# A change to a kernel

A Trainium2 kernel in raw Bass. Each change is traced through the code before it is run; then its result is given, and at the end why.

## The inputs

From the reference program:

~~~python
D_MODEL = 1024
BATCH = 1
SEQ = 512
DEPTH = 1
CHUNK = 64
N_MEM = 256
EPS = 1e-6
NEG_INF = -1e30
N_NORMS = 6
BRANCH_DIM = D_MODEL // 2
N_BRANCH = 3
HEAD_DIM = 64
A_Q_HEADS = BRANCH_DIM // HEAD_DIM
A_KV_HEADS = 2
A_GROUP = A_Q_HEADS // A_KV_HEADS
A_Q_DIM = A_Q_HEADS * HEAD_DIM
A_KV_DIM = A_KV_HEADS * HEAD_DIM
WINDOW = 128
WINDOW_CHUNKS = WINDOW // CHUNK
ATT_BLOCK = 128
SGU_CHUNK = 128
SGU_GROUPS = 4
SGU_DIM = BRANCH_DIM
SGU_GROUP_DIM = SGU_DIM // SGU_GROUPS
POOL_WINDOWS = (2, 4, 8, 16)
POOL_GROUPS = 4
POOL_DIM = BRANCH_DIM
POOL_GROUP_DIM = POOL_DIM // POOL_GROUPS
IN_SIZES = (A_Q_DIM, A_KV_DIM, A_KV_DIM, SGU_DIM, SGU_DIM, POOL_DIM, N_BRANCH * D_MODEL)
IN_DIM = A_Q_DIM + 2 * A_KV_DIM + 2 * SGU_DIM + POOL_DIM + N_BRANCH * D_MODEL
MEM_HEADS = 4
MEM_HEAD_DIM = 128
MEM_DIM = MEM_HEADS * MEM_HEAD_DIM
D_FF = 4 * D_MODEL
MLA_HEADS = 8
MLA_Q_RANK = 384
MLA_KV_RANK = 256
MLA_NOPE_DIM = 64
MLA_ROPE_DIM = 32
MLA_V_DIM = 64
FOX_HEADS = 8
def setup_inputs(seed=0):
    out = dict(first_inputs(seed))
    for name, value in second_inputs(seed + 1).items():
        if name != "x":
            out[name + "_2"] = value
    return out
def setup_inputs(seed=0):
    import zlib
    import numpy as np
    out = dict(_drawn_inputs(seed))
    spreads = {}
    factors = {'attn_sinks': 8.0,
     'b_ada_2': 8.0,
     'norm1_g_2': 8.0,
     'mla_qa_g_2': 8.0,
     'mla_kva_g_2': 8.0,
     'w_uq_2': 4.902,
     'mla_q_g_2': 8.0,
     'mla_k_g_2': 8.0,
     'fox_q_g_2': 8.0,
     'fox_k_g_2': 8.0,
     'b_f_2': 4.184,
     'norm2_g_2': 8.0}
    for name, (base, spread) in spreads.items():
        noise = np.random.default_rng([zlib.crc32(name.encode()), seed]).standard_normal(out[name].shape)
        drawn = base * np.exp(spread * noise) if base else spread * noise
        out[name] = __import__('jax').numpy.asarray(drawn.astype(out[name].dtype))
    for name, factor in factors.items():
        out[name] = (out[name] * factor).astype(out[name].dtype)
    return out
~~~

## The kernel

This version passes the check below. Parts that the changes do not touch are left out, as marked.

~~~python
import math
from contextlib import ExitStack
import numpy as np
import concourse.bass as bass
from concourse import mybir
F32 = mybir.dt.float32
U32 = mybir.dt.uint32
I32 = mybir.dt.int32
ALU = mybir.AluOpType
ACT = mybir.ActivationFunctionType
AX_X = mybir.AxisListType.X
ds = bass.ds
P = 128
SEQ = 512
NT = SEQ // P
D = 1024
KB = D // P
N_MEM = 256
EPS = 1e-6
FAR = 1e30
FF_BLOCKS = 32
CH = 1024
RING = 4
TOPK = 16
HEADS = 8
N_KEYS = 128
QK = 96
ROPE_HALF = 16
POOL_PAD = 16
UG = 4
ROWS_PER_TILE = HEADS * TOPK
PER_HEAD = TOPK // UG
AHEAD = 14
W_RING = 24
QUERY_GROUPS = 2 * (HEADS - 1)
COLS = {}
_at = 0
for _name, _n in (("c", 8), ("g0", 8), ("g1", 8), ("g2", 8), ("g3", 8), ("g4", 8), ("g5", 8),
                  ("g_mem", 8), ("pool_scale", 4), ("qa_g", 3), ("kva_g", 2), ("norm1_g", 8)):
    COLS[_name] = slice(_at, _at + _n)
    _at += _n
N_COLS = _at
ROWS = {}
_at = 0
for _name, _n in (("sinks", 8), ("b_f", 8), ("mla_q_g", QK), ("mla_k_g", QK), ("fox_q_g", 64), ("fox_k_g", 64)):
    ROWS[_name] = slice(_at, _at + _n)
    _at += _n
N_ROWS = _at
CST = {"ident": slice(0, 128), "mask_band": slice(128, 384), "mask_causal": slice(384, 896),
       "iota16": slice(896, 912), "inv_freq": slice(912, 928)}
N_CST = 928
STREAM = (("sgu_v", 4), ("pool_c", 4), ("sgu_u", 4), ("kv_mem_k", 4), ("kv_mem_v", 4), ("v_attn", 1), ("q_attn", 4), ("k_attn", 1), ("gate0", 8), ("branch0", 4), ("gate1", 8), ("branch1", 4), ("gate2", 8), ("branch2", 4),
          ("out", 8), ("q_mem", 4), ("o_mem", 4), ("up", 32), ("down", 32),
          ("cq_ckv", 5), ("misc", 1), ("fox_q", 4), ("fox_k", 4), ("fox_v", 4), ("ukv", 2), ("uq", 3), ("o2", 8), ("pq", 16))
N_CHUNKS = sum(n for _, n in STREAM)
LIN_MOD_COLS = 27 + 8 + 48 + 8 + 4 + 8 + 32 + 8 + 1
MAGIC = 12582912.0
TWO_PI_A = 6.28125
TWO_PI_B = 0.0019350051879882812
TWO_PI_C = 2 * math.pi - TWO_PI_A - TWO_PI_B
class Steps:
    def __init__(self, eng, own):
        self.eng, self.own, self.count, self.loop = eng, own, {}, None
    def value(self, sem):
        n = self.count.get(sem.name, 0)
        if self.loop is not None and sem.name in self.loop[1]:
            reg, per, base = self.loop
            return reg * per[sem.name] + n
        return n
    def tell(self, ins, sem, by=1):
        self.count[sem.name] = self.count.get(sem.name, 0) + by
        ins.then_inc(sem, by)
    def __call__(self, ins, sem=None):
        sem = self.own if sem is None else sem
        self.tell(ins, sem)
        self.eng.wait_ge(sem, self.value(sem))
    def enter(self, reg, per):
        self.loop = (reg, {s.name: k for s, k in per}, dict(self.count))
    def leave(self, iterations):
        _, per, base = self.loop
        for name, k in per.items():
            assert self.count[name] - base.get(name, 0) == k, (name, self.count[name], base.get(name, 0), k)
            self.count[name] = base.get(name, 0) + k * iterations
        self.loop = None
# ... lines 85 to 102 left out
def build(nc, T, out):
    plan = attention_plan()
    with ExitStack() as ctx:
        def sb(name, shape, dt=F32):
            return ctx.enter_context(nc.sbuf_tensor(name, shape, dt))
        def sem(name):
            return ctx.enter_context(nc.semaphore(name))
        main = sb("main", [P, 4 * 4096 + 20480])
        def region(lo, *shape):
            n = int(np.prod(shape))
            v = main[:, lo:lo + n]
            if len(shape) == 2:
                return v.rearrange("p (a b) -> p a b", a=shape[0])
            if len(shape) == 3:
                return v.rearrange("p (a b c) -> p a b c", a=shape[0], b=shape[1])
            return v
        X0, H0, Z0, S0, A0 = 0, 4096, 8192, 12288, 16384
# ... lines 120 to 152 left out
        q_tok = region(H0, NT, HEADS, QK)
        cqT = region(A0 + 4096, 5, SEQ)
        fqT = region(A0 + 8192, 4, SEQ)
        fkT = region(A0 + 10240, 4, SEQ)
        f_row = region(A0 + 12288, HEADS, SEQ)
        v_mla = region(A0 + 16384, NT, 512)
        v_fox = region(A0 + 18432, NT, 512)
        fq_tok = region(Z0, NT, 512)
        fk_tok = region(Z0 + 2048, NT, 512)
        sq_tok = region(S0, NT, HEADS * QK)
        rope_tmp = region(S0 + 3072, 1024)
        oT = region(H0, KB, SEQ)
        u_rows = region(A0, 2 * UG, D)
        v_rows = region(A0 + 8192, 2 * UG, D)
        x_tok = region(A0 + 16384, NT, D)
        h2_tok = region(S0, NT, D)
        h2T = region(Z0, KB, SEQ)
        qpT = region(X0, 2 * HEADS, SEQ)
        ring = sb("ring", [P, RING, CH])
        ada_ring = sb("ada_ring", [P, 2, CH])
        sub_keys = ada_ring[:, :, :].rearrange("p a b -> p (a b)").rearrange("p (k n) -> p k n", n=N_KEYS)
        mod = sb("mod", [P, 6, D])
        scores = [mod[:, 0:2, :].rearrange("p a b -> p (a b)"), ring[:, 0:2, :].rearrange("p a b -> p (a b)")]
        onehot = sb("onehot", [P, 2 * TOPK * TOPK])
        cols = sb("cols", [P, N_COLS])
        rows = sb("rows", [P, N_ROWS])
# ... lines 179 to 190 left out
        sink_e = sb("sink_e", [P, 2, HEADS])
        ident = cst[:, CST["ident"]]
        cand = cst[:, CST["mask_band"]]
        small = sb("small", [P, 580])
        def sm(lo, n):
            return small[:, lo:lo + n]
# ... lines 197 to 207 left out
        fq_col = sm(548, 32).rearrange("p (t h) -> p t h", t=NT)
        pos_i = sb("pos_i", [P, NT], I32)
        f_cum = diag[0:HEADS, :, :].rearrange("p a b -> p (a b)")
        f_log = mod[0:HEADS, 0, 0:512]
        psum = [ctx.enter_context(nc.psum_tensor(f"bank{i}", [P, 512], F32)) for i in range(8)]
        names = ("consts_in cols_in rows_in x_in mem_in sgu_in ada_b_in pos_in sub_in sel_in gn2_in "
                 "w_used lin_ready lin_evacuated sq_ready sumsq_ready std_ready diag_ready rbc_ready h_ready mem_ready "
                 "ones_ready acc_zero sig_c x_ready silu_ready v_sq_ready vstd_ready vs_ready wsp_ready yb_ready pooled_ready "
                 "pads_zero merged_ready hid_ready ada_used mod_ready cqn_ready "
                 "s_ready neg_ready p_ready pt_ready pt_copied av_done o_normed ot_ready ot_copied sink_arg sink_exp "
                 "fl_arg fl_exp fl_ready f_cum_ready trig_arg trig_ready gain_ready tok_sq tok_ss tok_std tok_ready "
                 "h2_sq h2_std h2_ready x2_ready sc_ready sc_copied top_arg top_exp "
                 "u_used gl_ready w_ready dg_ready v_used y_ready y_added stored "
                 "pe_own act_own dve_own pool_own").split()
        S = {n: sem(n) for n in names}
        w_landed = [sem(f"w_landed{i}") for i in range(RING)]
        ada_landed = [sem(f"ada_landed{i}") for i in range(2)]
        u_landed = [sem(f"u_landed{i}") for i in range(2 * UG)]
        v_landed = [sem(f"v_landed{i}") for i in range(2 * UG)]
        idx = sb("idx", [P, NT, ROWS_PER_TILE], U32)
        gate_w = sb("gate_w", [P, 2, ROWS_PER_TILE])
        top_v = sm(0, 2 * TOPK)
        top_i = sb("top_i", [P, 2 * TOPK], U32)
        top_if = sm(32, 2 * TOPK)
        best_v = sm(64, TOPK)
        best_i = sb("best_i", [P, TOPK], U32)
        best_hi = sb("best_hi", [P, 2 * TOPK], U32)
        best_f = sm(80, 2 * TOPK)
        e_f = sm(112, 2 * TOPK)
        gsum = sm(144, 2)
        dots = sm(146, 2 * UG).rearrange("p (a b) -> p a b", a=2)
        gl = sm(154, 2 * UG).rearrange("p (a b) -> p a b", a=2)
        wts = sm(162, W_RING * UG).rearrange("p (a b) -> p a b", a=W_RING)
        wdiag = diag
        block = ctx.enter_context(nc.Block())
        @block.sync
        def _(sp):
            w = T["w_stream"]
            sp.dma_start(cols[:, :], T["cols"]).then_inc(S["cols_in"], 16)
            for s in range(RING):
                sp.dma_start(ring[:, s, :], w[s]).then_inc(w_landed[s], 16)
            n = N_CHUNKS // RING
            with sp.Fori(1, n) as i:
                for s in range(RING):
                    sp.wait_ge(S["w_used"], i * RING + (s - RING + 1))
                    sp.dma_start(ring[:, s, :], w[ds(i * RING + s, 1)].rearrange("a p n -> p (a n)")).then_inc(w_landed[s], 16)
            for c in range(n * RING, N_CHUNKS):
                sp.wait_ge(S["w_used"], c - RING + 1)
                sp.dma_start(ring[:, c % RING, :], w[c]).then_inc(w_landed[c % RING], 16)
            for t in range(NT):
                sp.wait_ge(S["y_added"], t + 1)
                sp.dma_start(out[t * P:(t + 1) * P, :], x_tok[:, t, :]).then_inc(S["stored"], 16)
            sp.wait_ge(S["stored"], 16 * NT)
        @block.gpsimd
        def _(gp):
            gp.memset(ones[:, :], 1.0).then_inc(S["ones_ready"], 1)
            gp.memset(eps[:, :], EPS).then_inc(S["ones_ready"], 1)
            gp.memset(mod[:, :, :].rearrange("p a b -> p (a b)"), 0.0).then_inc(S["acc_zero"], 1)
            gp.dma_start(memT, T["memT"]).then_inc(S["mem_in"], 16)
            gp.dma_start(inv_cnt, T["inv_cnt"].to_broadcast([P, 4 * SEQ]).rearrange("p (a b) -> p a b", a=4)).then_inc(S["sgu_in"], 16)
            gp.dma_start(region(Z0 + 2048, 1024), T["sgu_rows"].to_broadcast([P, 1024])).then_inc(S["sgu_in"], 16)
            gp.dma_start(w_pool, T["w_pool"]).then_inc(S["sgu_in"], 16)
            gp.dma_start(w_spT, T["w_spT"]).then_inc(S["sgu_in"], 16)
            gp.dma_start(rows[:, :], T["rows"].to_broadcast([P, N_ROWS])).then_inc(S["rows_in"], 16)
            gp.dma_start(pos_i[:, :], T["positions"]).then_inc(S["pos_in"], 16)
            gp.wait_ge(S["acc_zero"], 1)
            gp.dma_start(mod[0:1, :, :].rearrange("p a b -> p (a b)"), T["b_ada"]).then_inc(S["ada_b_in"], 16)
            for p in range(48):
                if p >= 2:
                    gp.wait_ge(S["ada_used"], p - 1)
                k, s = p // 6, p % 6
                gp.dma_start(ada_ring[:, p % 2, :], T["w_ada"][k * P:(k + 1) * P, s * D:(s + 1) * D]).then_inc(ada_landed[p % 2], 16)
            gp.wait_ge(S["ada_used"], 48)
            gp.dma_start(sub_keys, T["sub_keys"]).then_inc(S["sub_in"], 16)
            gp.wait_ge(S["lin_evacuated"], LIN_MOD_COLS)
            gp.dma_start(sel, T["sel"]).then_inc(S["sel_in"], 16)
            gp.wait_ge(S["f_cum_ready"], 1)
            gp.dma_start(mod[:, 0, :], T["norm2_g"].to_broadcast([P, D])).then_inc(S["gn2_in"], 16)
            def gather(rows_buf, table, slot, t, j, landed):
                gp.indirect_dma_start(rows_buf[:, slot, :], None, table,
                                      bass.IndirectOffsetOnAxis(ap=idx[:, t, j:j + 1], axis=0)).then_inc(landed[slot], 16)
            n_groups = NT * ROWS_PER_TILE // UG
            per_tile = ROWS_PER_TILE // UG
            for g in range(n_groups + AHEAD + 1):
                if g < n_groups:
                    t, j0 = g // per_tile, g % per_tile * UG
                    if g % PER_HEAD == 0:
                        gp.wait_ge(S["top_arg"], g // PER_HEAD + 1)
                        if g == 0:
                            gp.wait_ge(S["x2_ready"], 2 * NT)
                    for s in range(UG):
                        if g >= 2:
                            gp.wait_ge(S["u_used"], UG * (g - 2) + s + 1)
                        gather(u_rows, T["peer_u"], g % 2 * UG + s, t, j0 + s, u_landed)
                q = g - (AHEAD + 1)
                if q >= 0:
                    t, j0 = q // per_tile, q % per_tile * UG
                    for s in range(UG):
                        if q >= 2:
                            gp.wait_ge(S["v_used"], UG * (q - 2) + s + 1)
                        gather(v_rows, T["peer_v"], q % 2 * UG + s, t, j0 + s, v_landed)
        @block.tensor
        def _(pe):
            st = Steps(pe, S["pe_own"])
            chunk = [0]
            release = [0]
            lin = [0]
            loop = [None]
            mm = pe.matmul
            def mmw(o, lhsT, rhs, **kw):
                ins = pe.matmul(o, lhsT, rhs, **kw)
                if release[0]:
                    ins.then_inc(S["w_used"], release[0])
                    release[0] = 0
                return ins
            def take():
                c = chunk[0]
                chunk[0] += 1
                v = 16 * (c // RING + 1)
                if loop[0] is not None:
                    v = loop[0][0] * (16 * (loop[0][1] // RING)) + v
                pe.wait_ge(w_landed[c % RING], v)
                return ring[:, c % RING, :]
            def bank():
                n = lin[0] - 3
                if loop[0] is not None:
                    pe.wait_ge(S["lin_evacuated"], loop[0][0] * loop[0][2] + n)
                elif n > 0:
                    pe.wait_ge(S["lin_evacuated"], n)
                lin[0] += 1
                return psum[(lin[0] - 1) % 4]
            def results(ins, n=1):
                ins.then_inc(S["lin_ready"], n)
            def loops(n, chunks, outs, body):
                assert chunks % RING == 0 and outs % 4 == 0 and lin[0] >= 4 and release[0] == 1
                c0, l0 = chunk[0], lin[0]
                with pe.Fori(0, n) as i:
                    loop[0] = (i, chunks, outs)
                    body()
                    loop[0] = None
                assert chunk[0] == c0 + chunks and lin[0] == l0 + outs and release[0] == 1
                chunk[0], lin[0] = c0 + n * chunks, l0 + n * outs
            def linear_fm(src, n_chunks, kb=KB, width=SEQ, first_wait=None):
                for c in range(n_chunks):
                    w = take()
                    for m in range(KB // kb):
                        b = bank()
                        for k in range(kb):
                            if first_wait is not None and c == 0 and m == 0:
                                first_wait(k)
                            last = mmw(b[:, 0:width], w[:, (m * kb + k) * P:(m * kb + k + 1) * P], src[:, k, 0:width],
                                      start=k == 0, stop=k == kb - 1)
                        results(last)
                    release[0] += 1
            def linear_tok(src, n_chunks, width, tiles=NT, kb=KB, first_wait=None):
                banks = [bank() for _ in range(tiles)]
                for c in range(n_chunks):
                    w = take()
                    for kk in range(kb // n_chunks):
                        k = c * (kb // n_chunks) + kk
                        if first_wait is not None:
                            first_wait(k)
                        for t in range(tiles):
# ... lines 371 to 375 left out
            sq_seen = [0]
            def norm(nb, tiles=NT, first=0):
                for k in range(nb):
                    sq_seen[0] += 1
                    pe.wait_ge(S["sq_ready"], sq_seen[0])
                    for t in range(tiles):
                        last = mm(psum[6][:, t:t + 1], sqT[:, first + k, t * P:(t + 1) * P], ones[:, 0:1],
                                  start=k == 0 and t == 0, stop=k == nb - 1, skip_group_check=True)
                last.then_inc(S["sumsq_ready"], 1)
                norms[0] += 1
                pe.wait_ge(S["diag_ready"], norms[0])
                mm(psum[7][:, 0:tiles * P], ones[:, :], diag[:, 0:tiles, :], start=True, stop=True).then_inc(S["rbc_ready"], 1)
            h_seen = [0]
            def h_block(k):
                pe.wait_ge(S["h_ready"], h_seen[0] + k + 1)
            def attend(kind, q_of, k_of, v_of):
# ... lines 392 to 395 left out
                for i in range(n + 6):
                    if i < n:
# ... lines 398 to 401 left out
                        b0, nk = x["blocks"][0], len(x["blocks"]) * P
                        mm(psum[3 + u % 3][:, 0:nk], q_of(x), k_of(x, b0 * P, nk), start=True, stop=True).then_inc(S["s_ready"], 1)
                    if 2 <= i <= n + 1:
                        x = units[i - 2]
# ... lines 406 to 487 left out
            def down():
                for m in range(4):
                    b = bank()
                    for q in range(4):
                        w = take()
                        for k in range(KB):
                            last = mmw(b[:, :], w[:, k * P:(k + 1) * P], hid[:, q * KB + k, :],
                                      start=q == 0 and k == 0, stop=q == 3 and k == KB - 1)
                        release[0] += 1
                    results(last)
# ... lines 498 to 518 left out
            pe.wait_ge(S["cqn_ready"], 5)
            def linear_latent(first, nb, width):
                ws = []
                for half in range(2):
                    banks = [bank() for _ in range(NT)]
                    for k in range(nb):
                        if half == 0:
                            ws.append(take())
                        for t in range(NT):
                            last = mmw(banks[t][:, 0:width], cqT[:, first + k, t * P:(t + 1) * P],
                                       ws[k][:, half * width:(half + 1) * width], start=k == 0, stop=k == nb - 1)
                    results(last, NT)
                release[0] += nb
# ... lines 532 to 545 left out
            def latent_heads(src):
                for h in range(HEADS):
                    b = bank()
                    for t in range(NT):
                        last = pe.transpose(b[0:QK, t * P:(t + 1) * P], src[:, t, h, :], ident)
                    results(last)
# ... lines 552 to 572 left out
            for t in range(NT):
                for half in range(2):
                    b = bank()
                    for j in range(4):
                        last = pe.transpose(b[:, j * P:(j + 1) * P], xT[:, half * 4 + j, t * P:(t + 1) * P], ident)
                    results(last)
            linear_tok(oT, 4, 512)
            linear_tok(oT, 4, 512)
            for t in range(NT):
                pe.wait_ge(S["h2_ready"], t + 1)
                for half in range(2):
                    b = bank()
                    for j in range(4):
                        last = pe.transpose(b[:, j * P:(j + 1) * P], h2_tok[:, t, (half * 4 + j) * P:(half * 4 + j + 1) * P], ident)
                    results(last)
            pe.wait_ge(S["lin_evacuated"], lin[0])
            pe.wait_ge(S["sub_in"], 16)
            def key_scores(n):
                t, h = n // HEADS, n % HEADS
                if n >= 2:
                    pe.wait_ge(S["sc_copied"], n - 1)
                for p in range(2):
                    last = mm(psum[4 + n % 2][:, p * P:(p + 1) * P], qpT[:, 2 * h + p, t * P:(t + 1) * P],
                              sub_keys[:, 2 * h + p, :], start=True, stop=True)
                last.then_inc(S["sc_ready"], 1)
            def group(t, reg, q, first=False, last_group=False):
                y = [psum[(6, 0)[t % 2] + half] for half in range(2)]
                for s in range(UG):
                    n = t * per_tile + q
                    v = 16 * (n // 2 + 1)
                    dg = n * UG + s + 1
                    if reg is not None:
                        v = reg * 16 + v
                        dg = reg * (2 * UG) + dg
                    pe.wait_ge(v_landed[q % 2 * UG + s], v)
                    pe.wait_ge(S["dg_ready"], dg)
                    for half in range(2):
                        ins = mm(y[half][:, :], wdiag[:, s, :], v_rows[:, q % 2 * UG + s, half * 512:(half + 1) * 512],
                                 start=first and s == 0, stop=last_group and s == UG - 1)
                    ins.then_inc(S["v_used"], 1)
            per_tile = ROWS_PER_TILE // UG
            for h in range(HEADS):
                linear_fm(h2T, 2)
                pe.wait_ge(S["lin_evacuated"], lin[0])
                key_scores(h)
            for t in range(NT):
                if t + 1 < NT:
                    for h in range(HEADS):
                        key_scores(HEADS * (t + 1) + h)
                if t >= 2:
                    pe.wait_ge(S["y_added"], t - 1)
                group(t, None, 0, first=True)
                group(t, None, 1)
                with pe.Fori(0, per_tile // 2 - 2) as i:
                    group(t, i, 2)
                    group(t, i, 3)
                group(t, None, per_tile - 2)
                group(t, None, per_tile - 1, last_group=True)
        @block.scalar
        def _(ac):
            st = Steps(ac, S["act_own"])
            lin = [0]
            loop = [None]
            def ready(n=1):
                lin[0] += n
                v = lin[0]
                if loop[0] is not None:
                    v = loop[0][0] * loop[0][1] + v
                ac.wait_ge(S["lin_ready"], v)
                return psum[(lin[0] - 1) % 4]
            def evac(dst, func=ACT.Copy, width=512, rows_=P, src=None, **kw):
                b = ready()
                s = b[0:rows_, 0:width] if src is None else src(b)
                ac.activation(dst, s, func, **kw).then_inc(S["lin_evacuated"], 1)
            def squares(src_of, nb, width=SEQ, wait=None):
                for k in range(nb):
                    if wait is not None:
                        wait(k)
                    ac.activation(sqT[:, k, 0:width], src_of(k), ACT.Square).then_inc(S["sq_ready"], 1)
            norms = [0]
            def norm_std(width, tiles=NT):
                norms[0] += 1
                ac.wait_ge(S["sumsq_ready"], norms[0])
                ac.activation(std[:, 0:tiles], psum[6][:, 0:tiles], ACT.Sqrt, scale=1.0 / width, bias=eps[:, 0:1])\
                  .then_inc(S["std_ready"], 1)
# ... lines 658 to 674 left out
            ac.wait_ge(S["v_sq_ready"], NT)
            ac.activation(std[:, :], rstd[:, :], ACT.Sqrt, scale=1.0 / 512, bias=eps[:, 0:1]).then_inc(S["vstd_ready"], 1)
            for j in range(4):
                evac(kmT[:, j, :], width=N_MEM)
# ... lines 679 to 685 left out
            def attend(kind, dst):
# ... lines 687 to 689 left out
                for i in range(n + 6):
# ... lines 691 to 703 left out
                    if 2 <= i <= n + 1:
# ... lines 705 to 708 left out
                        if u >= 2:
                            ac.wait_ge(S["av_done"], u - 1)
                        ac.activation(probsT[:, u % 2, 0:nk], psum[6 + u % 2][:, 0:nk], ACT.Copy).then_inc(S["pt_copied"], 1)
                        if x["last"]:
                            tile_end[i + 3] = (x["g"], x["t"])
                    if i in tile_end:
                        g, t = tile_end[i]
                        ac.wait_ge(S["ot_ready"], g + 1)
                        ac.activation(dst[:, 0:4, t * P:(t + 1) * P],
                                      psum[2][:, :].rearrange("p (a b) -> p a b", a=4), ACT.Copy).then_inc(S["ot_copied"], 1)
                assert len(tile_end) == NT
            attend("band", yaT)
# ... lines 721 to 738 left out
            def z_evac(k):
                b = ready()
                ac.activation(sqT[:, k, :], b[:, :], ACT.Square).then_inc(S["sq_ready"], 1)
                ac.activation(zT[:, k, :], b[:, :], ACT.Copy).then_inc(S["lin_evacuated"], 1)
            def residual_norms(k):
                squares(lambda b: xT[:, b, :], KB, wait=lambda b: ac.wait_ge(S["x_ready"], KB * k + b + 1))
# ... lines 745 to 773 left out
            for k in range(5):
                b = ready()
                ac.activation(sqT[:, k, :], b[:, :], ACT.Square).then_inc(S["sq_ready"], 1)
                ac.activation(cqT[:, k, :], b[:, :], ACT.Copy).then_inc(S["lin_evacuated"], 1)
            for t in range(NT):
                evac(misc_tok[:, t, :], width=40)
            def tok(dst):
                for t in range(NT):
                    evac(dst[:, t, :])
            def tok_squares(n, src, width):
                if n >= 1:
                    ac.wait_ge(S["tok_ss"], n)
                flat = src.rearrange("p t n -> p (t n)") if n < 2 else src.rearrange("p t h d -> p (t h d)")
                ac.activation(sq_tok.rearrange("p t n -> p (t n)")[:, 0:NT * HEADS * width], flat, ACT.Square)\
                  .then_inc(S["tok_std"], 1)
            def tok_std(n, width):
                ac.wait_ge(S["tok_ss"], n + 1)
                ac.activation(r_tok, ss_tok, ACT.Sqrt, scale=1.0 / width, bias=eps[:, 0:1]).then_inc(S["tok_std"], 1)
            tok(fq_tok)
            norm_std(384)
            norm_std(256)
            tok(fk_tok)
            ac.wait_ge(S["fl_arg"], 1)
            ac.activation(fl_b, fl_b, ACT.Exp, scale=-1.0).then_inc(S["fl_exp"], 1)
            ac.wait_ge(S["fl_exp"], 1)
            ac.activation(fl_b, fl_b, ACT.Ln, bias=ones[:, 0:1]).then_inc(S["fl_exp"], 1)
# ... lines 800 to 840 left out
            for t in range(NT):
                ac.wait_ge(S["x2_ready"], NT + t + 1)
                ac.activation(h2_tok[:, t, :], x_tok[:, t, :], ACT.Square, accum_out=std[:, t:t + 1]).then_inc(S["h2_sq"], 1)
                ac.wait_ge(S["h2_sq"], t + 1)
                ac.activation(rstd[:, t:t + 1], std[:, t:t + 1], ACT.Sqrt, scale=1.0 / D, bias=eps[:, 0:1]).then_inc(S["h2_std"], 1)
            for t in range(NT):
                for half in range(2):
                    b = ready()
                    ac.activation(h2T[:, half * 4:half * 4 + 4, t * P:(t + 1) * P],
                                  b[:, :].rearrange("p (a b) -> p a b", a=4), ACT.Copy).then_inc(S["lin_evacuated"], 1)
            def key_scores(n):
                if n % HEADS == 0 and n >= 2 * HEADS:
                    ac.wait_ge(S["top_arg"], n - HEADS)
                h = n % HEADS
                ac.wait_ge(S["sc_ready"], n + 1)
                ac.activation(scores[n // HEADS % 2][:, 2 * h * P:2 * (h + 1) * P], psum[4 + n % 2][:, 0:2 * P], ACT.Copy)\
                  .then_inc(S["sc_copied"], 1)
            def gate_exp(n):
                ac.wait_ge(S["top_arg"], n + 1)
                t, h = n // HEADS, n % HEADS
                g = gate_w[:, t % 2, h * TOPK:(h + 1) * TOPK]
                ac.activation(g, g, ACT.Exp, accum_out=gsum[:, n % 2:n % 2 + 1]).then_inc(S["top_exp"], 1)
            n_groups = NT * ROWS_PER_TILE // UG
            per_tile = ROWS_PER_TILE // UG
            def group(n):
                if n < n_groups:
                    ac.wait_ge(S["u_used"], UG * (n + 1))
                    if n >= 2:
                        ac.wait_ge(S["w_ready"], n - 1)
                    ac.activation(gl[:, n % 2, :], dots[:, n % 2, :], ACT.Gelu_apprx_tanh).then_inc(S["gl_ready"], 1)
                    if n % PER_HEAD == 2 and n // PER_HEAD + 2 < NT * HEADS:
                        gate_exp(n // PER_HEAD + 2)
                m = n - AHEAD
                if m >= 0:
                    ac.wait_ge(S["w_ready"], m + 1)
                    for s in range(UG):
                        if m >= 1:
                            ac.wait_ge(S["v_used"], UG * (m - 1) + s + 1)
                        ac.activation(wdiag[:, s, :], ident, ACT.Copy, scale=wts[:, m % W_RING, s:s + 1]).then_inc(S["dg_ready"], 1)
            for h in range(HEADS):
                for p in range(2):
                    evac(qpT[:, 2 * h + p, :])
                key_scores(h)
                if h < 2:
                    gate_exp(h)
                if h >= 1:
                    group(2 * h - 2)
                    group(2 * h - 1)
            for n in range(QUERY_GROUPS, n_groups + AHEAD):
                if n % per_tile == AHEAD and n // per_tile + 1 < NT:
                    for h in range(HEADS):
                        key_scores(HEADS * (n // per_tile + 1) + h)
                group(n)
        @block.vector
        def _(ve):
            st = Steps(ve, S["dve_own"])
            norms = [0]
            def spread(n_tiles=NT):
                norms[0] += 1
                ve.wait_ge(S["std_ready"], norms[0])
                st(ve.reciprocal(rstd[:, 0:n_tiles], std[:, 0:n_tiles]))
                st(ve.tensor_tensor(diag[:, 0:n_tiles, :], ident.unsqueeze(1).to_broadcast([P, n_tiles, P]),
                                    rstd[:, 0:n_tiles].unsqueeze(2).to_broadcast([P, n_tiles, P]), ALU.mult), S["diag_ready"])
                ve.wait_ge(S["rbc_ready"], norms[0])
            def scale_blocks(dst, src, gain, nb, sem_, width=SEQ):
                for k in range(nb):
                    st(ve.scalar_tensor_tensor(dst[:, k, :], src[:, k, :], gain[:, k:k + 1], psum[7][:, 0:width],
                                               ALU.mult, ALU.mult), sem_)
            def residual(gain, evacuated):
                spread()
                ve.wait_ge(S["lin_evacuated"], evacuated)
                for k in range(KB):
                    st(ve.scalar_tensor_tensor(zT[:, k, :], zT[:, k, :], gain[:, k:k + 1], psum[7][:, :], ALU.mult, ALU.mult))
                    st(ve.tensor_tensor(xT[:, k, :], xT[:, k, :], zT[:, k, :], ALU.add), S["x_ready"])
# ... lines 915 to 1076 left out
            def head_norm(n, src, gain, dd):
                flat = src.rearrange("p t n -> p (t n)") if n < 2 else src.rearrange("p t h d -> p (t h d)")
                v = flat.rearrange("p (a d) -> p a d", d=dd)
                ve.wait_ge(S["tok_std"], 2 * n + 1)
                st(ve.reduce_sum(ss_tok, sq_tok.rearrange("p t n -> p (t n)")[:, 0:32 * dd].rearrange("p (a d) -> p a d", d=dd), axis=AX_X),
                   S["tok_ss"])
                ve.wait_ge(S["tok_std"], 2 * n + 2)
                st(ve.reciprocal(r_tok, r_tok))
                st(ve.tensor_tensor(v, v, r_tok.unsqueeze(2).to_broadcast([P, 32, dd]), ALU.mult))
                st(ve.tensor_tensor(v, v, rows[:, ROWS[gain]].unsqueeze(1).to_broadcast([P, 32, dd]), ALU.mult),
                   S["tok_ready"] if n < 2 else None)
# ... lines 1088 to 1090 left out
                def times(dst, a, trig):
                    for t in range(NT):
                        tr = trig.rearrange("p (t d) -> p t d", t=NT)[:, t, :].unsqueeze(1).to_broadcast([P, HEADS, ROPE_HALF])
                        st(ve.tensor_tensor(dst[:, t, :, :], a[:, t, :, :], tr, ALU.mult))
# ... lines 1095 to 1117 left out
            for half in range(2):
                hs = slice(half * 512, (half + 1) * 512)
                for t in range(NT):
                    ve.wait_ge(S["lin_evacuated"], base + half * NT + t + 1)
                    st(ve.tensor_tensor(x_tok[:, t, hs], x_tok[:, t, hs], mod[:, 2, hs], ALU.mult))
                    st(ve.tensor_tensor(x_tok[:, t, hs], x_tok[:, t, hs], h2_tok[:, t, hs], ALU.add), S["x2_ready"])
# ... lines 1124 to 1128 left out
            def top16(vals, n, v_out, i_out):
                st(ve.max(v_out[:, 0:8], vals))
                st(ve.max_index(i_out[:, 0:8], v_out[:, 0:8], vals))
                st(ve.match_replace(vals, v_out[:, 0:8], vals, -3.0e38))
                st(ve.max(v_out[:, 8:16], vals))
                st(ve.max_index(i_out[:, 8:16], v_out[:, 8:16], vals))
            def route(n):
                t, h = n // HEADS, n % HEADS
                ve.wait_ge(S["sc_copied"], n + 1)
                for p in range(2):
                    k = 2 * h + p
                    top16(scores[t % 2][:, k * P:(k + 1) * P], P, top_v[:, p * TOPK:(p + 1) * TOPK], top_i[:, p * TOPK:(p + 1) * TOPK])
                st(ve.tensor_copy(top_if[:, :], top_i[:, :]))
                c3 = cand.rearrange("p (i j) -> p i j", i=TOPK)
                st(ve.tensor_tensor(c3, top_v[:, 0:TOPK].unsqueeze(2).to_broadcast([P, TOPK, TOPK]),
                                    top_v[:, TOPK:].unsqueeze(1).to_broadcast([P, TOPK, TOPK]), ALU.add))
                top16(cand, 256, best_v[:, :], best_i[:, :])
                st(ve.tensor_scalar(best_hi[:, 0:TOPK], best_i[:, :], 4, None, ALU.logical_shift_right))
                st(ve.tensor_scalar(best_hi[:, TOPK:], best_i[:, :], 15, None, ALU.bitwise_and))
                st(ve.tensor_copy(best_f[:, :], best_hi[:, :]))
                oh = onehot[:, :].rearrange("p (k i) -> p k i", i=TOPK)
                st(ve.tensor_tensor(oh, best_f[:, :].unsqueeze(2).to_broadcast([P, 2 * TOPK, TOPK]),
                                    cst[:, CST["iota16"]].unsqueeze(1).to_broadcast([P, 2 * TOPK, TOPK]), ALU.is_equal))
                for p in range(2):
                    o = oh[:, p * TOPK:(p + 1) * TOPK, :]
                    st(ve.tensor_tensor(o, o, top_if[:, p * TOPK:(p + 1) * TOPK].unsqueeze(1).to_broadcast([P, TOPK, TOPK]), ALU.mult))
                st(ve.reduce_sum(e_f[:, :], oh, axis=AX_X))
                st(ve.scalar_tensor_tensor(e_f[:, 0:TOPK], e_f[:, 0:TOPK], float(N_KEYS), e_f[:, TOPK:], ALU.mult, ALU.add))
                st(ve.tensor_copy(idx[:, t, h * TOPK:(h + 1) * TOPK], e_f[:, 0:TOPK]))
                st(ve.tensor_scalar(gate_w[:, t % 2, h * TOPK:(h + 1) * TOPK], best_v[:, :], best_v[:, 0:1], None, ALU.subtract), S["top_arg"])
                ve.wait_ge(S["top_exp"], n + 1)
                st(ve.reciprocal(gsum[:, n % 2:n % 2 + 1], gsum[:, n % 2:n % 2 + 1]))
                g = gate_w[:, t % 2, h * TOPK:(h + 1) * TOPK]
                st(ve.tensor_scalar(g, g, gsum[:, n % 2:n % 2 + 1], None, ALU.mult))
            route(0)
            route(1)
            per_tile = ROWS_PER_TILE // UG
            def weigh(n):
                t, q = n // per_tile, n % per_tile
                ve.wait_ge(S["gl_ready"], n + 1)
                if n >= W_RING:
                    ve.wait_ge(S["dg_ready"], UG * (n - W_RING + 1))
                st(ve.tensor_tensor(wts[:, n % W_RING, :], gl[:, n % 2, :], gate_w[:, t % 2, q * UG:(q + 1) * UG], ALU.mult), S["w_ready"])
            def finish(t):
                ve.wait_ge(S["v_used"], ROWS_PER_TILE * (t + 1))
                for half in range(2):
                    hs = slice(half * 512, (half + 1) * 512)
                    st(ve.tensor_tensor(h2_tok[:, t, hs], psum[(6, 0)[t % 2] + half][:, :], mod[:, 5, hs], ALU.mult))
                    st(ve.tensor_tensor(x_tok[:, t, hs], x_tok[:, t, hs], h2_tok[:, t, hs], ALU.add),
                       S["y_added"] if half else None)
            for t in range(NT):
                for q in range(per_tile):
                    n = t * per_tile + q
                    for s in range(UG):
                        slot = n % 2 * UG + s
                        ve.wait_ge(u_landed[slot], 16 * (n // 2 + 1))
                        if n >= 2 and s == 0:
                            ve.wait_ge(S["gl_ready"], n - 1)
                        st(ve.tensor_tensor_reduce(out=u_rows[:, slot, :], in0=u_rows[:, slot, :], in1=h2_tok[:, t, :], scale=1.0,
                                                   scalar=0.0, op0=ALU.mult, op1=ALU.add, accum_out=dots[:, n % 2, s:s + 1]), S["u_used"])
                    if n >= 1:
                        weigh(n - 1)
                    if n % PER_HEAD == 2 and n // PER_HEAD + 2 < NT * HEADS:
                        route(n // PER_HEAD + 2)
                    if t >= 1 and q == AHEAD + 6:
                        finish(t - 1)
            weigh(NT * per_tile - 1)
            finish(NT - 1)
def _chunks_fm(w, kb=KB):
    K, N = w.shape
    blocks = w.reshape(K // P, P, N // P, P).transpose(2, 1, 0, 3)
    blocks = blocks.reshape(N // P, P, K)
    if K <= CH:
        m = CH // K
        return blocks.reshape(N // P // m, m, P, K).transpose(0, 2, 1, 3).reshape(-1, P, CH)
    return blocks.reshape(N // P, P, K // CH, CH).transpose(0, 2, 1, 3).reshape(-1, P, CH)
def _chunks_tok(w, pad=0):
    K, N = w.shape
    per = CH // N
    if pad:
        a = w.reshape(K // P, P, N).transpose(1, 0, 2).reshape(1, P, K // P * N)
        return np.concatenate([a, np.zeros((1, P, CH - a.shape[2]), w.dtype)], axis=2)
    if N * (K // P) < CH or CH % N:
        a = w.reshape(K // P, P, N)
        return np.concatenate([a, np.zeros((K // P, P, CH - N), w.dtype)], axis=2) if N < CH else a
    return w.reshape(K // P // per, per, P, N).transpose(0, 2, 1, 3).reshape(-1, P, CH)
def lay_out(i):
    g = lambda n: np.asarray(i[n])
    x, w_in, w_in2 = g("x")[0], g("w_in")[0], g("w_in_2")
    col = lambda v: v.reshape(-1, P).T
# ... lines 1219 to 1240 left out
    gn = g("g_norm")[0]
    cols = np.concatenate([col(g("c_2")[0])] + [col(gn[k]) for k in range(6)] +
                          [col(g("g_mem")[0]), col(g("pool_scale")[0]), col(g("mla_qa_g_2")), col(g("mla_kva_g_2")),
                           col(g("norm1_g_2"))], axis=1)
    rows = np.concatenate([g("attn_sinks")[0], g("b_f_2"), g("mla_q_g_2"), g("mla_k_g_2"), g("fox_q_g_2"), g("fox_k_g_2")])[None]
    r, c = np.arange(P)[:, None], np.arange(256)[None]
    qc, kc = r // 64 + 2, c // 64
    band = np.where((kc <= qc) & (kc >= qc - 2), 0.0, FAR)
    causal = np.where(np.arange(SEQ)[None] <= r + SEQ - P, 0.0, FAR)
    inv_freq = (np.float32(10000.0) ** (-np.arange(0, 32, 2, dtype=np.float32) / np.float32(32))).astype(np.float32)
    cst = np.concatenate([np.eye(P), band, causal, np.tile(np.arange(16), (P, 1)), np.tile(inv_freq, (P, 1))], axis=1).astype(np.float32)
    t = np.arange(SEQ)
    inv_cnt = np.concatenate([1.0 / np.minimum(t + 1, w) for w in (2, 4, 8, 16)]).astype(np.float32)[None]
    sel = np.repeat(np.eye(HEADS), P, axis=1).astype(np.float32)
    c_ = np.ascontiguousarray
    return {
        "w_stream": c_(np.concatenate(parts, axis=0)), "xT": c_(fm(x)), "memT": c_(fm(g("mem")[0])), "cols": c_(cols),
        "rows": c_(rows), "cst": c_(cst), "inv_cnt": c_(inv_cnt), "sel": c_(sel),
        "sgu_rows": c_(np.concatenate([g("g_sgu")[0], g("b_spatial")[0].reshape(-1)])[None]),
        "w_pool": c_(g("w_pool")[0].transpose(1, 0, 2)), "w_spT": c_(g("w_spatial")[0].transpose(2, 0, 1)),
        "positions": c_(g("positions_2")[0].reshape(NT, P).T), "b_ada": c_(g("b_ada_2")[None]), "w_ada": c_(g("w_ada_2")),
        "norm2_g": c_(g("norm2_g_2")[None]),
        "sub_keys": c_(g("sub_keys_2").reshape(2 * HEADS, N_KEYS, P).transpose(2, 0, 1)),
        "peer_u": c_(g("peer_u_2")), "peer_v": c_(g("peer_v_2")),
    }
def kernel(**inputs):
    import concourse.bacc as bacc
    from concourse.bass_utils import run_bass_kernel_spmd
    nc = bacc.Bacc("TRN2", target_bir_lowering=False, num_devices=1)
    arrays = lay_out(inputs)
    T = {n: nc.dram_tensor("in_" + n, a.shape, mybir.dt.from_np(a.dtype), kind="ExternalInput").ap() for n, a in arrays.items()}
    out = nc.dram_tensor("out", (SEQ, D), F32, kind="ExternalOutput").ap()
    build(nc, T, out)
    r = run_bass_kernel_spmd(nc, [{"in_" + n: a for n, a in arrays.items()}], core_ids=[0])
    return np.asarray(r.results[0]["out"]).reshape(1, SEQ, D)
~~~

## The check

Each version is built for the chip and then run in the instruction-level simulator with its race detector on. The run must end, and the outputs must be finite and agree with the reference within bounds. A version can fail by a data race, a semaphore race, a deadlock, NaN or inf, wrong values, a read of memory that it has not written, or a refusal by the build. The simulator fills memory that was never written with NaN and refuses most reads of bytes that still belong to an earlier tile.

## Change 1, to the kernel above

~~~diff
--- before.py
+++ after.py
@@ -27,12 +27,13 @@
 QK = 96
 ROPE_HALF = 16
 POOL_PAD = 16
-UG = 4
+UG = 2
+SLOTS = 8
+G_BUFS = SLOTS // UG
 ROWS_PER_TILE = HEADS * TOPK
 PER_HEAD = TOPK // UG
-AHEAD = 14
-W_RING = 24
-QUERY_GROUPS = 2 * (HEADS - 1)
+AHEAD = 1
+W_RING = 8
 COLS = {}
 _at = 0
 for _name, _n in (("c", 8), ("g0", 8), ("g1", 8), ("g2", 8), ("g3", 8), ("g4", 8), ("g5", 8),
@@ -162,8 +163,7 @@
         sq_tok = region(S0, NT, HEADS * QK)
         rope_tmp = region(S0 + 3072, 1024)
         oT = region(H0, KB, SEQ)
-        u_rows = region(A0, 2 * UG, D)
-        v_rows = region(A0 + 8192, 2 * UG, D)
+        pair_rows = region(A0, SLOTS, 2, D)
         x_tok = region(A0 + 16384, NT, D)
         h2_tok = region(S0, NT, D)
         h2T = region(Z0, KB, SEQ)
@@ -217,13 +217,12 @@
                  "s_ready neg_ready p_ready pt_ready pt_copied av_done o_normed ot_ready ot_copied sink_arg sink_exp "
                  "fl_arg fl_exp fl_ready f_cum_ready trig_arg trig_ready gain_ready tok_sq tok_ss tok_std tok_ready "
                  "h2_sq h2_std h2_ready x2_ready sc_ready sc_copied top_arg top_exp "
-                 "u_used gl_ready w_ready dg_ready v_used y_ready y_added stored "
+                 "u_used gl_ready w_ready dg_ready v_used y_added stored "
                  "pe_own act_own dve_own pool_own").split()
         S = {n: sem(n) for n in names}
         w_landed = [sem(f"w_landed{i}") for i in range(RING)]
         ada_landed = [sem(f"ada_landed{i}") for i in range(2)]
-        u_landed = [sem(f"u_landed{i}") for i in range(2 * UG)]
-        v_landed = [sem(f"v_landed{i}") for i in range(2 * UG)]
+        pair_landed = [sem(f"pair_landed{i}") for i in range(SLOTS)]
         idx = sb("idx", [P, NT, ROWS_PER_TILE], U32)
         gate_w = sb("gate_w", [P, 2, ROWS_PER_TILE])
         top_v = sm(0, 2 * TOPK)
@@ -283,29 +282,16 @@
             gp.dma_start(sel, T["sel"]).then_inc(S["sel_in"], 16)
             gp.wait_ge(S["f_cum_ready"], 1)
             gp.dma_start(mod[:, 0, :], T["norm2_g"].to_broadcast([P, D])).then_inc(S["gn2_in"], 16)
-            def gather(rows_buf, table, slot, t, j, landed):
-                gp.indirect_dma_start(rows_buf[:, slot, :], None, table,
-                                      bass.IndirectOffsetOnAxis(ap=idx[:, t, j:j + 1], axis=0)).then_inc(landed[slot], 16)
-            n_groups = NT * ROWS_PER_TILE // UG
-            per_tile = ROWS_PER_TILE // UG
-            for g in range(n_groups + AHEAD + 1):
-                if g < n_groups:
-                    t, j0 = g // per_tile, g % per_tile * UG
-                    if g % PER_HEAD == 0:
-                        gp.wait_ge(S["top_arg"], g // PER_HEAD + 1)
-                        if g == 0:
-                            gp.wait_ge(S["x2_ready"], 2 * NT)
-                    for s in range(UG):
-                        if g >= 2:
-                            gp.wait_ge(S["u_used"], UG * (g - 2) + s + 1)
-                        gather(u_rows, T["peer_u"], g % 2 * UG + s, t, j0 + s, u_landed)
-                q = g - (AHEAD + 1)
-                if q >= 0:
-                    t, j0 = q // per_tile, q % per_tile * UG
-                    for s in range(UG):
-                        if q >= 2:
-                            gp.wait_ge(S["v_used"], UG * (q - 2) + s + 1)
-                        gather(v_rows, T["peer_v"], q % 2 * UG + s, t, j0 + s, v_landed)
+            for n in range(NT * ROWS_PER_TILE):
+                t, j = n // ROWS_PER_TILE, n % ROWS_PER_TILE
+                if j % TOPK == 0:
+                    gp.wait_ge(S["top_arg"], n // TOPK + 1)
+                if n == 0:
+                    gp.wait_ge(S["x2_ready"], 2 * NT)
+                if n >= SLOTS:
+                    gp.wait_ge(S["v_used"], n - SLOTS + 1)
+                gp.indirect_dma_start(pair_rows[:, n % SLOTS, :, :].rearrange("p a b -> p (a b)"), None, T["peer_uv"],
+                                      bass.IndirectOffsetOnAxis(ap=idx[:, t, j:j + 1], axis=0)).then_inc(pair_landed[n % SLOTS], 16)
         @block.tensor
         def _(pe):
             st = Steps(pe, S["pe_own"])
@@ -595,22 +581,16 @@
                     last = mm(psum[4 + n % 2][:, p * P:(p + 1) * P], qpT[:, 2 * h + p, t * P:(t + 1) * P],
                               sub_keys[:, 2 * h + p, :], start=True, stop=True)
                 last.then_inc(S["sc_ready"], 1)
-            def group(t, reg, q, first=False, last_group=False):
+            per_tile = ROWS_PER_TILE // UG
+            def group(t, q):
                 y = [psum[(6, 0)[t % 2] + half] for half in range(2)]
                 for s in range(UG):
-                    n = t * per_tile + q
-                    v = 16 * (n // 2 + 1)
-                    dg = n * UG + s + 1
-                    if reg is not None:
-                        v = reg * 16 + v
-                        dg = reg * (2 * UG) + dg
-                    pe.wait_ge(v_landed[q % 2 * UG + s], v)
-                    pe.wait_ge(S["dg_ready"], dg)
+                    n = (t * per_tile + q) * UG + s
+                    pe.wait_ge(S["dg_ready"], n + 1)
                     for half in range(2):
-                        ins = mm(y[half][:, :], wdiag[:, s, :], v_rows[:, q % 2 * UG + s, half * 512:(half + 1) * 512],
-                                 start=first and s == 0, stop=last_group and s == UG - 1)
+                        ins = mm(y[half][:, :], wdiag[:, n % (2 * UG), :], pair_rows[:, n % SLOTS, 1, half * 512:(half + 1) * 512],
+                                 start=q == 0 and s == 0, stop=q == per_tile - 1 and s == UG - 1)
                     ins.then_inc(S["v_used"], 1)
-            per_tile = ROWS_PER_TILE // UG
             for h in range(HEADS):
                 linear_fm(h2T, 2)
                 pe.wait_ge(S["lin_evacuated"], lin[0])
@@ -621,13 +601,8 @@
                         key_scores(HEADS * (t + 1) + h)
                 if t >= 2:
                     pe.wait_ge(S["y_added"], t - 1)
-                group(t, None, 0, first=True)
-                group(t, None, 1)
-                with pe.Fori(0, per_tile // 2 - 2) as i:
-                    group(t, i, 2)
-                    group(t, i, 3)
-                group(t, None, per_tile - 2)
-                group(t, None, per_tile - 1, last_group=True)
+                for q in range(per_tile):
+                    group(t, q)
         @block.scalar
         def _(ac):
             st = Steps(ac, S["act_own"])
@@ -868,26 +843,23 @@
                     if n >= 2:
                         ac.wait_ge(S["w_ready"], n - 1)
                     ac.activation(gl[:, n % 2, :], dots[:, n % 2, :], ACT.Gelu_apprx_tanh).then_inc(S["gl_ready"], 1)
-                    if n % PER_HEAD == 2 and n // PER_HEAD + 2 < NT * HEADS:
+                    if n % PER_HEAD == PER_HEAD // 2 and n // PER_HEAD + 2 < NT * HEADS:
                         gate_exp(n // PER_HEAD + 2)
                 m = n - AHEAD
                 if m >= 0:
                     ac.wait_ge(S["w_ready"], m + 1)
                     for s in range(UG):
-                        if m >= 1:
-                            ac.wait_ge(S["v_used"], UG * (m - 1) + s + 1)
-                        ac.activation(wdiag[:, s, :], ident, ACT.Copy, scale=wts[:, m % W_RING, s:s + 1]).then_inc(S["dg_ready"], 1)
+                        if m >= 2:
+                            ac.wait_ge(S["v_used"], UG * (m - 2) + s + 1)
+                        ac.activation(wdiag[:, m % 2 * UG + s, :], ident, ACT.Copy, scale=wts[:, m % W_RING, s:s + 1]).then_inc(S["dg_ready"], 1)
             for h in range(HEADS):
                 for p in range(2):
                     evac(qpT[:, 2 * h + p, :])
                 key_scores(h)
                 if h < 2:
                     gate_exp(h)
-                if h >= 1:
-                    group(2 * h - 2)
-                    group(2 * h - 1)
-            for n in range(QUERY_GROUPS, n_groups + AHEAD):
-                if n % per_tile == AHEAD and n // per_tile + 1 < NT:
+            for n in range(n_groups + AHEAD):
+                if n % per_tile == per_tile // 2 and n // per_tile + 1 < NT:
                     for h in range(HEADS):
                         key_scores(HEADS * (n // per_tile + 1) + h)
                 group(n)
@@ -1180,17 +1152,18 @@
                 for q in range(per_tile):
                     n = t * per_tile + q
                     for s in range(UG):
-                        slot = n % 2 * UG + s
-                        ve.wait_ge(u_landed[slot], 16 * (n // 2 + 1))
+                        slot = n * UG + s
+                        ve.wait_ge(pair_landed[slot % SLOTS], 16 * (slot // SLOTS + 1))
                         if n >= 2 and s == 0:
                             ve.wait_ge(S["gl_ready"], n - 1)
-                        st(ve.tensor_tensor_reduce(out=u_rows[:, slot, :], in0=u_rows[:, slot, :], in1=h2_tok[:, t, :], scale=1.0,
+                        u_row = pair_rows[:, slot % SLOTS, 0, :]
+                        st(ve.tensor_tensor_reduce(out=u_row, in0=u_row, in1=h2_tok[:, t, :], scale=1.0,
                                                    scalar=0.0, op0=ALU.mult, op1=ALU.add, accum_out=dots[:, n % 2, s:s + 1]), S["u_used"])
                     if n >= 1:
                         weigh(n - 1)
-                    if n % PER_HEAD == 2 and n // PER_HEAD + 2 < NT * HEADS:
+                    if n % PER_HEAD == PER_HEAD // 2 and n // PER_HEAD + 2 < NT * HEADS:
                         route(n // PER_HEAD + 2)
-                    if t >= 1 and q == AHEAD + 6:
+                    if t >= 1 and q == 2:
                         finish(t - 1)
             weigh(NT * per_tile - 1)
             finish(NT - 1)
@@ -1261,7 +1234,7 @@
         "positions": c_(g("positions_2")[0].reshape(NT, P).T), "b_ada": c_(g("b_ada_2")[None]), "w_ada": c_(g("w_ada_2")),
         "norm2_g": c_(g("norm2_g_2")[None]),
         "sub_keys": c_(g("sub_keys_2").reshape(2 * HEADS, N_KEYS, P).transpose(2, 0, 1)),
-        "peer_u": c_(g("peer_u_2")), "peer_v": c_(g("peer_v_2")),
+        "peer_uv": c_(np.concatenate([g("peer_u_2"), g("peer_v_2")], axis=1)),
     }
 def kernel(**inputs):
     import concourse.bacc as bacc
~~~

### Trace

1. Hunks in the diff's order.
- Constants: `UG` 4→2, `SLOTS` 8, `G_BUFS` 4, `AHEAD` 14→1, `W_RING` 24→8; `PER_HEAD` becomes 8; `QUERY_GROUPS` goes.
- `pair_rows = region(A0, SLOTS, 2, D)` replaces `u_rows` and `v_rows`.
- Semaphores: `y_ready` goes; eight `pair_landed` replace the sixteen `u_landed`/`v_landed`.
- Pool: one gather per row from `peer_uv`, with slot reuse gated on `v_used`.
- PE `group`: diagonal slot `n % (2 * UG)`, right operand in `pair_rows`, no wait on a landing; the `Fori` becomes a Python loop.
- ACT: `gate_exp` at `PER_HEAD // 2`; diagonals double-buffered with a `v_used` wait two groups back; groups leave the query loop; next-tile `key_scores` moves to `per_tile // 2`.
- DVE: waits on `pair_landed`, `route` at `PER_HEAD // 2`, `finish` at q 2.
- `lay_out`: `peer_uv`, a concatenation along axis 1.

2. Space and shapes. `pair_rows` holds 8·2·1024 = 16384 floats, from 16384 to 32768. `x_tok` starts at A0 + 16384 = 32768, so they touch without overlap, over the same span the two old buffers took. One slot flattens to 2048 contiguous floats, which equals a `peer_uv` row: u first, v second. Index 0 is u for DVE and index 1 is v for PE. In `small`, `dots` needs 4 columns at 146, `gl` 4 at 154, `wts` 16 at 162; all shrink. `wdiag` is indexed 0 to 3, and `diag` already served four slots. These close on the shapes.

3. Earlier contents of A0. Does the first gather overwrite live data in slots 4 to 7, the former `v_rows` range, which used to be filled much later? The aliases last in use there are `fqT`, `fkT` and `f_row`. Pool waits `x2_ready >= 2 * NT` at n=0. That count follows the evacuation of `linear_tok(oT, ...)`, whose input is the attention output built from those buffers. The printed chain orders the gathers after those reads, although the attention lines themselves are partly left out.

4. Landing order for PE. `group` no longer waits on a landing semaphore. Is the v half ordered before the matmul? DVE waits `pair_landed[slot % SLOTS]` at 16·(slot//8+1), then increments `u_used`; ACT waits `u_used`, increments `gl_ready`; DVE `weigh` increments `w_ready`; ACT writes the diagonal and increments `dg_ready`; PE waits `n + 1`. One DMA fills both halves, so the chain covers v. Each slot has its own semaphore, and its refill waits `v_used`, so only one DMA is in flight per semaphore. Reuse at n=8 needs `v_used` 1, the PE read of row 0, itself after the DVE read. Ordered.

5. Routing against groups on DVE and ACT. At n=4 DVE reads u rows 8 and 9, runs `weigh(3)`, then `route(2)`; ACT `group(4)` does the gelu, then `gate_exp(2)` waiting `top_arg` 3. `weigh(3)` needs `gl_ready` 4, which ACT gives in `group(3)`. `route(2)` then waits `top_exp` 3, issued by that same `gate_exp(2)`. No cycle arises between these two engines. Rows 8 and 9 do need `v_used` 1 and 2 from PE, so PE's progress matters next.

6. PE order around tile 0. After the eight query heads, the loop at t=0 issues, before any group:
`for h in range(HEADS): key_scores(HEADS * (t + 1) + h)`, that is key_scores 8 through 15. Each has `if n >= 2: pe.wait_ge(S["sc_copied"], n - 1)`. The query loop on ACT copies heads 0 to 7, so `sc_copied` reaches 8. PE's key_scores(8) needs 7 and passes; key_scores(9) needs 8 and passes; key_scores(10) needs 9. Only ACT's copy of score 8 supplies the ninth increment.

7. When does ACT copy score 8? The loop is now `for n in range(n_groups + AHEAD)` with `if n % per_tile == per_tile // 2`. `per_tile` is 128//2 = 64, so the first match is n=32. ACT must get through groups 0 to 31 first.

8. ACT groups by hand, all of tile 0.
- n=0: waits `u_used` 2; gelu; m = -1, no diagonal.
- n=1: waits `u_used` 4; gelu; m=0 waits `w_ready` 1, writes diagonal slots 0 and 1 with no `v_used` wait.
- n=2: waits `w_ready` 1, gelu; m=1 writes slots 2 and 3, still no `v_used` wait. `dg_ready` is now 4.
- n=3: waits `u_used` 8, which rows 0 to 7 satisfy since Pool filled eight slots without waiting; gelu; m=2 waits `w_ready` 3, then, since m >= 2, `ac.wait_ge(S["v_used"], UG * (m - 2) + s + 1)` with s=0, i.e. `v_used` 1.

9. Who increments `v_used`? Only PE's `group`, by `ins.then_inc(S["v_used"], 1)`. Its first trip is `group(0, 0)`, placed after key_scores(15) in the PE stream. PE is held at key_scores(10) on `sc_copied` 9. ACT is held at n=3 on `v_used` 1, with the copy of score 8 twenty-nine groups later in its own stream. Semaphore waits are taken in each engine's stream order, and the Trainium skill's VectorE/ScalarE queues are strict FIFO, so neither can step past its wait.

10. Could anything else supply either count? `sc_copied` is incremented only in ACT's `key_scores` as printed, and `v_used` only in `group`. Pool is at n=8 waiting `v_used` 1. DVE finishes u for group 3 and `weigh(2)`, then waits for row 8 in `pair_landed[0]` at 32. All four stop; SP waits on `y_added`.

11. How the former arrangement escaped. With `AHEAD` 14 the copy came at n % 32 == 14, before `group(14)`, the first to write a diagonal; the first `v_used` wait came at m=1, n=15. So all eight scores were copied before ACT needed PE. The new values put the copy at 32 while the `v_used` need begins at 3. The removed ordering is what matters.

12. Remaining places, briefly. `finish(t - 1)` at q=2 waits `v_used` 128·t; by then DVE has finished group 2 of the new tile, and `weigh` of the old tile's last group was done at q=0. ACT issues that diagonal at q=0's group. That one is satisfiable, though never reached. `W_RING` of 8 against an `AHEAD` of 1 leaves ample room; `weigh` at n=8 needs `dg_ready` 2.

13. Weighing. Storage, operand shapes and landing order close. The cycle of steps 6 to 9 depends on no timing: it occurs in tile 0 on every schedule, before any output row is stored, and no earlier race or uninitialised read was found. The forecast is a hang, with PE waiting on `sc_copied` 9 and ACT waiting on `v_used` 1.

Verdict before the run: it deadlocks (chance of passing: 3 in 100).

### Result

The version deadlocked.

~~~text
DeadlockException: Deadlock detected!
simulate(): machine quiescent with 42 timeline(s) still parked — deadlock:
  core 0 I-105: parked on SemWait { wait: SyncWait { sync_type: semaphore, id: 173, ant_name: Some("y_added"), wait_mode: sem_ge_imm, wait_value: Some(1), wait_reg: None }, receive_overhead_ns: 0 }
  core 0 I-12571: parked on SemWait { wait: SyncWait { sync_type: semaphore, id: 185, ant_name: Some("pair_landed0"), wait_mode: sem_ge_imm, wait_value: Some(32), wait_reg: None }, receive_overhead_ns: 11 }
  core 0 I-255: parked on SemWait { wait: SyncWait { sync_type: semaphore, id: 172, ant_name: Some("v_used"), wait_mode: sem_ge_imm, wait_value: Some(1), wait_reg: None }, receive_overhead_ns: 8 }
  core 0 I-5681: parked on SemWait { wait: SyncWait { sync_type: semaphore, id: 165, ant_name: Some("sc_copied"), wait_mode: sem_ge_imm, wait_value: Some(9), wait_reg: None }, receive_overhead_ns: 29 }
[cut]
~~~

## Trying a fix

Steps 6 to 10 found it: PE is parked on `sc_copied` 9, ACT on `v_used` 1, Pool's refill stops DVE at `pair_landed0` 32, SP waits on `y_added` 1. The copies at `per_tile // 2` must move to `AHEAD`, after the previous tile's last diagonal.

~~~diff
--- before.py
+++ after.py
@@ -860,5 +860,5 @@
                     gate_exp(h)
             for n in range(n_groups + AHEAD):
-                if n % per_tile == per_tile // 2 and n // per_tile + 1 < NT:
+                if n % per_tile == AHEAD and n // per_tile + 1 < NT:
                     for h in range(HEADS):
                         key_scores(HEADS * (n // per_tile + 1) + h)
~~~

In tile 0 the copies precede `group(1)`, ACT's first diagonal. At n = 64·t + 1 `group(64·t)` has already written the last diagonal of tile t - 1, so PE can reach its `key_scores`. `top_arg` 8·t was supplied in the previous tile, so reuse of `scores` is safe. `finish(t - 1)` at q 2 needs only matmuls PE has issued by then. No count or space changes; the remaining risk is a race or a bound hidden by the deadlock. Chance of passing: 88 in 100.

The patched version passed the check.

The run confirms in the simulator that the moved copies end the deadlock; it was not on a chip. The patch cures the fault; it gives up the mid-tile place of ACT's copies. "must move to `AHEAD`" is too strong: with the copies left at `per_tile // 2`, PE's block could instead move behind at least 29 and at most 31 of its tile's groups. "matmuls PE has issued by then" is false: `finish(t - 1)` may wait for them, but they do not depend on it.

## Why change 1 failed

The rule comes from the code: each engine takes its waits in stream order, so a wait must not depend on an increment behind another engine's wait for something the first issues later. Before the change, a lookahead of fourteen groups kept the copies ahead of ACT's first need of PE's groups. A chip would hang too: the Trainium skill's page Debugging Trainium Hangs names unsatisfiable semaphore waits as a cause.

The trace in hindsight. The forecast was right, and by the real cause; steps 6 to 9 decided it, and step 10's parked waits for Pool, DVE and SP fit the printed message. The part of the message that is printed shows one wait on `v_used` 1 and names no engine, so that both ACT and Pool stop on it comes from the code.

Step 8 is false in "Pool filled eight slots without waiting": at n=0 Pool waits `top_arg` 1 and `x2_ready` 8; rows 0 to 7 only lack a `v_used` wait. The counts stand. Step 9's strict FIFO covers ACT but not PE, whose queue may pull weight loads ahead of matmuls in flight; PE's matmuls stay in program order, so its conclusion stands. Step 11's "before ACT needed PE" holds for `v_used` only, since the copies themselves wait on PE's `sc_ready`.

Step 3 rests partly on left-out attention lines; the patched version keeps the same `pair_rows` placement, and its pass settles that for the simulator. The pass also settles the landing order of step 4 and the `finish` of step 12 there.

To carry over. When a change alters the lookahead between engines or the trip at which one engine serves another, write out both engines' streams and check that the server's waits before the serving trip need, directly or through other engines, nothing that the served engine issues after its own wait.
